# A change to a kernel

A Trainium2 kernel in Tile. Each change is traced through the code before it is run; then its result is given, and at the end why.

## The inputs

From the reference program:

~~~python
D_MODEL = 1024
BATCH = 1
SEQ = 256
DEPTH = 2
MLA_HEADS = 8
QK_NOPE_DIM = 64
QK_ROPE_DIM = 32
V_HEAD_DIM = 64
QK_HEAD_DIM = QK_NOPE_DIM + QK_ROPE_DIM
Q_LORA_RANK = D_MODEL // 4
KV_LORA_RANK = D_MODEL // 8
ROPE_BASE = 10000.0
Q_BLOCK = 128
LRU_WIDTH = D_MODEL // 2
LRU_HEADS = 8
LRU_HEAD_DIM = LRU_WIDTH // LRU_HEADS
CONV_WIDTH = 4
LRU_C = 8.0
IN_SPLITS = (Q_LORA_RANK, KV_LORA_RANK, QK_ROPE_DIM, LRU_WIDTH, LRU_WIDTH, D_MODEL, D_MODEL)
D_IN = sum(IN_SPLITS)
D_FF = 11 * D_MODEL // 4
N_EXPERTS = 8
TOP_K = 2
D_FF_EXPERT = 7 * D_MODEL // 2
MOE_BLOCK = 256
N_DENSE = (DEPTH + 1) // 2
N_MOE = DEPTH // 2
RMS_EPS = 1e-6
kernel_name = 'hybrid_mla_rglru_moe_block'
~~~

The reference program's inputs, by name, type and shape:

~~~text
x: float32 [1, 256, 1024]
positions: int32 [1, 256]
norm1_g: float32 [2, 1024]
w_in: float32 [2, 1024, 3488]
q_norm_g: float32 [2, 256]
w_uq: float32 [2, 256, 768]
kv_norm_g: float32 [2, 128]
w_ukv: float32 [2, 128, 1024]
qk_q_g: float32 [2, 96]
qk_k_g: float32 [2, 96]
w_up_attn: float32 [2, 512, 1024]
conv_w: float32 [2, 4, 512]
conv_b: float32 [2, 512]
w_rg: float32 [2, 8, 64, 64]
b_rg: float32 [2, 512]
w_ig: float32 [2, 8, 64, 64]
b_ig: float32 [2, 512]
lru_lambda: float32 [2, 512]
w_up_lru: float32 [2, 512, 1024]
w_o: float32 [2, 1024, 1024]
norm2_g: float32 [2, 1024]
ffn_w_gate: float32 [1, 1024, 2816]
ffn_w_up: float32 [1, 1024, 2816]
ffn_w_down: float32 [1, 2816, 1024]
moe_router: float32 [1, 1024, 8]
moe_w_gate: float32 [1, 8, 1024, 3584]
moe_w_up: float32 [1, 8, 1024, 3584]
moe_w_down: float32 [1, 8, 3584, 1024]
~~~

## The kernel

This version passes the check below. Parts that the changes do not touch are left out, as marked.

~~~python
import math
from contextlib import ExitStack
import concourse.bass as bass
import concourse.tile as tile
from concourse import mybir
from concourse.bass import ds
from concourse._compat import with_exitstack
from concourse.masks import make_identity
F32 = mybir.dt.float32
F32R = mybir.dt.float32r
BF16 = mybir.dt.bfloat16
I32 = mybir.dt.int32
U32 = mybir.dt.uint32
AF = mybir.ActivationFunctionType
OP = mybir.AluOpType
AX = mybir.AxisListType
PSUM = bass.MemoryType.PSUM
EPS = 1e-6
D, S, H = 1024, 256, 8
DB = D // 128
NOPE, ROPE, VD = 64, 32, 64
QD = NOPE + ROPE
QR, KVR = 256, 128
LW = 512
FF = 2816
# ... lines 26 to 32 stand in the diff
def f32(ap):
    return ap.bitcast(F32)
@with_exitstack
def trunk_kernel(ctx: ExitStack, tc: tile.TileContext, x, positions, norm1_g, w_in, q_norm_g, w_uq,
                 kv_norm_g, w_ukv, qk_q_g, qk_k_g, w_up_attn, conv_w, conv_b, w_rg, b_rg, w_ig, b_ig,
                 lru_lambda, w_up_lru, w_o, norm2_g, ffn_w_gate, ffn_w_up, ffn_w_down, moe_router,
                 moe_w_gate, moe_w_up, moe_w_down, out):
    nc = tc.nc
    V, A, PE, G, SP = nc.vector, nc.scalar, nc.tensor, nc.gpsimd, nc.sync
    DIN = w_in.shape[2]
    def pool(name, side=None, bufs=1, space=None):
        kw = dict(name=name, bufs=bufs, reuse_waits="tile")
# ... lines 45 to 50 left out
    psum = pool("psum", space=PSUM)
    hl = pool("hl", "left")
    rawA = pool("rawA", "left")
    raw_pools = [rawA]
    n_raw = [0]
    def bank(tag="mm", shape=(128, 512), name="bk"):
        t = psum.tile([128, 512], F32, name=name, tag=tag, bufs=4)
        return t
    def raw_tile(cols=4096):
        n_raw[0] += 1
        if len(raw_pools) > 1 and n_raw[0] % (NRAW_A + NRAW_B) >= NRAW_A:
            return raw_pools[1].tile([128, 4096], F32, name="raw", tag="rawB", bufs=NRAW_B)
        return rawA.tile([128, 4096], F32, name="raw", tag="rawA", bufs=NRAW_A)
    def load(src, offset, row, rows_of, cols):
        t = raw_tile()
# ... lines 66 to 72 stand in the diff
        lo = hl.tile([128, 1024], F32R, name="wl", tag="wl", bufs=NPIECE)
# ... lines 74 to 80 stand in the diff
        V.tensor_sub(lo, src, f32(hi))
    def mm3(o, l, r, start, stop, **kw):
        PE.matmul(o, l[0], r[0], start=start, stop=False, **kw)
        PE.matmul(o, l[0], r[1], start=False, stop=False, **kw)
        PE.matmul(o, l[1], r[0], start=False, stop=stop, **kw)
    xin = pool("xin", "right")
# ... lines 87 to 122 stand in the diff
        for i, ap in enumerate((qk_q_g, qk_k_g)):
            G.dma_start(grope[:, i], dram(ap, NOPE, [[0, 128], [QD, 2], [1, ROPE]]))
        pos_i = consts.tile([128, 2], I32, name="pos_i")
        G.dma_start(pos_i, dram(positions, 0, [[1, 128], [128, 2]]))
        import numpy as np
        inv = (np.float32(10000.0) ** (-np.arange(0, ROPE, 2, dtype=np.float32) / np.float32(ROPE))).astype(np.float32)
        invt = consts.tile([128, 16], F32, name="invt")
        for j in range(16):
            G.memset(invt[:, j:j + 1], float(inv[j]))
        pos_f = consts.tile([128, 2], F32, name="pos_f")
        V.tensor_copy(pos_f, pos_i)
        ang = consts.tile([128, 2, 2, 16], F32, name="ang")
        kk = consts.tile([128, 2, 2, 16], F32, name="kk")
        for t in range(2):
            for c in range(2):
                V.tensor_scalar(ang[:, t, c], invt, pos_f[:, t:t + 1], None, op0=OP.mult)
                V.tensor_scalar(kk[:, t, c], ang[:, t, c], 1.0 / (2 * math.pi), 0.25 if c == 0 else 0.0,
                                op0=OP.mult, op1=OP.add)
        V.tensor_scalar(kk, kk, 12582912.0, None, op0=OP.add)
        V.tensor_scalar(kk, kk, 12582912.0, None, op0=OP.subtract)
# ... lines 143 to 146 left out
        for c in (c1, c2, c3):
            V.scalar_tensor_tensor(ang, kk, -c, ang, op0=OP.mult, op1=OP.add)
        for t in range(2):
            V.tensor_scalar(ang[:, t, 0], ang[:, t, 0], math.pi / 2, None, op0=OP.add)
        V.tensor_scalar(ang, ang, 3.1415925, -3.1415925, op0=OP.min, op1=OP.max)
        cs = consts.tile([128, 2, 2, 16], F32, name="cs")
        A.activation(cs, ang, AF.Sin)
        for l in range(2):
            for i in range(2):
                rt = consts.tile([128, 2, 2, 2, 16], F32, name=f"rtab{l}{i}")
                for t in range(2):
                    g = grope[:, i, l].rearrange("p (h j) -> p h j", h=2)
                    V.tensor_tensor(rt[:, t], cs[:, t][:, :, None, :].to_broadcast([128, 2, 2, 16]),
                                    g[:, None].to_broadcast([128, 2, 2, 16]), op=OP.mult)
                cst["rtab", l, i] = rt
        gqk = consts.tile([128, 2], F32, name="gqk")
        V.memset(gqk, 1.0)
        V.tensor_mul(gqk[:NOPE], col("qg", 0, 2)[:NOPE], col("kg", 0, 2)[:NOPE])
        cmask = consts.tile([128, 128], F32, name="cmask")
        G.memset(cmask, 0.0)
        G.affine_select(out=cmask, in_=cmask, compare_op=OP.is_ge, fill=NEG, base=0, pattern=[[-1, 128]],
                        channel_multiplier=1)
        zr = consts.tile([128, 128], F32R, name="zr")
# ... lines 170 to 176 stand in the diff
        V.tensor_scalar(den, ex, 2.0, None, op0=OP.add)
        V.reciprocal(den, den)
        sv = consts.tile([128, 8], F32, name="sv")
        V.tensor_mul(sv, ex, den)
        s2 = consts.tile([128, 8], F32, name="s2")
        V.tensor_mul(s2, sv, sv)
        hr = consts.tile([128, 8], F32, name="hr")
        V.memset(hr, 2.0 / 17)
        for k in range(7, -1, -1):
            V.tensor_mul(hr, hr, s2)
            V.tensor_scalar(hr, hr, 2.0 / (2 * k + 1), None, op0=OP.add)
        V.tensor_mul(hr, hr, sv)
        nz = consts.tile([128, 8], F32, name="nz")
        V.tensor_scalar(nz, lam, -1.0, 0.0, op0=OP.mult, op1=OP.max)
        V.tensor_add(hr, hr, nz)
        lc = consts.tile([128, 3, 8], F32, name="lc")
        V.tensor_scalar(lc[:, 0], hr, -8.0, None, op0=OP.mult)
        V.tensor_scalar(lc[:, 1], hr, 8.0, None, op0=OP.mult)
        V.tensor_scalar(lc[:, 2], hr, -16.0, None, op0=OP.mult)
        cst.update(gqk=gqk, cmask=cmask, zr=zr, lc=lc)
    def rsqrt(pl, m, n, name):
        g = pl.tile([128, n], I32, name="rg_i", tag=f"rg_i{name}")
        y = f32(g)
        a = pl.tile([128, n], F32, name="rg_a", tag=f"rg_a{name}")
        V.tensor_scalar(g, m.bitcast(I32), 1, None, op0=OP.logical_shift_right)
        V.tensor_scalar(g, g, -1.0, float(0x5f3759df), op0=OP.mult, op1=OP.add)
        for k in range(3):
            G.tensor_mul(a, m, y)
            G.tensor_mul(a, a, y)
            G.tensor_scalar(a, a, -0.5, 1.5, op0=OP.mult, op1=OP.add)
            G.tensor_mul(m if k == 2 else y, y, a)
    class Norm:
        def __init__(self, pl, gname, l, bcast=True):
            self.g, self.l, self.pl, self.bcast = gname, l, pl, bcast
            self.h = (pl.tile([128, DB, S], F32R, name="hh", tag="hh"), pl.tile([128, DB, S], F32R, name="hlo", tag="hlo"))
            self.acc = pl.tile([128, S], F32, name="nacc", tag="nacc")
        def block(self, j):
            g = col(self.g, self.l * DB + j)
# ... lines 215 to 221 stand in the diff
            ps = bank(tag)
# ... lines 223 to 229 stand in the diff
                for t in range(2):
                    PE.transpose(pb[:, t * 128:(t + 1) * 128], self.rs[:, t:t + 1].to_broadcast([128, 128]), ident)
                self.rb = self.pl.tile([128, S], F32, name="rb", tag="rb")
                V.tensor_copy(self.rb, pb[:, :S])
    norm_pool = pool("norm", "left")
    def load_small(tile_, src, offset, row, rows_of, cols, eng=None):
        (eng or SP).dma_start(tile_, dram(src, offset, [[row, 128], [128 * row, rows_of], [1, cols]]))
    def mixer(l, norm, norm_out):
        mb = pool(f"mixB{l}", "left")
# ... lines 239 to 253 stand in the diff
                    mm3(a[:, :S], (ph[:, j], pl[:, j]), (hh[:, j], lo[:, j]), j == 0, j == DB - 1)
            if pair[0] == 0:
                norm.scales()
                rb = norm.rb
            for c, a in zip(pair, accs):
                if c == 288:
                    krT = ma.tile([128, S], F32, name="krT", tag="csq", bufs=3)
                    V.tensor_mul(krT, a[:, :S], rb)
                    continue
                b = c // 128
                V.tensor_mul(cq[:, b], a[:, :S], rb)
                sq = ma.tile([128, S], F32, name="csq", tag="csq", bufs=3)
                A.activation(sq, cq[:, b], AF.Square, scale=1.0 / 16 if b < 2 else 1.0)
                A.activation(cq[:, b], cq[:, b], AF.Copy, scale=col("qn", 2 * l + b) if b < 2 else col("kvn", l))
# ... lines 268 to 273 stand in the diff
        bd = []
        for w in (w_rg, w_ig):
            b = ma.tile([128, 4, 128], F32, name="bd", tag="bd", bufs=2)
            G.memset(b, 0.0)
            for s in range(2):
# ... lines 279 to 310 stand in the diff
            s4 = src.rearrange("p n (h j) -> p n h j", h=2)
            V.tensor_tensor(ra, s4, tab[:, None, 0].to_broadcast([128, n, 2, 16]), op=OP.mult)
# ... lines 313 to 343 stand in the diff
            ms = ma.tile([128, H], F32, name="msk", tag="msk", bufs=2)
# ... lines 345 to 397 stand in the diff
            V.tensor_reduce(mx[:, :n], ps, axis=AX.X, op=OP.max, negate=True)
            V.tensor_mul(mx[:, :n], mx[:, :n], fq[:, t, hs])
            p = ma.tile([128, n, nk], F32, name="p", tag="p", bufs=2)
# ... lines 401 to 445 stand in the diff
            for k in range(2):
                b = 2 * hb + k
                cw = [col("cw", l * 16 + i * 4 + b) for i in range(4)]
                V.tensor_scalar(xc[:, k], xl[:, b], cw[3], col("cb", l * 4 + b), op0=OP.mult, op1=OP.add)
                for i in range(3):
# ... lines 451 to 491 stand in the diff
        ml = mc.tile([128, DB, S], F32R, name="ml")
        if l == 1:
            raw_pools.append(pool("rawB", "right"))
        wb = load(w_up_lru, l * LW * D, D, 4, D)
        wa = load(w_up_attn, l * LW * D, D, 4, D)
        for j2 in range(4):
            c = slice(j2 * 256, (j2 + 1) * 256)
            bh, bl = split(wb[:, :, c])
            ah, al = split(wa[:, :, c])
            for jj in range(2):
                j = j2 * 2 + jj
                q = slice(jj * 128, (jj + 1) * 128)
                pb = bank()
                for k in range(4):
                    mm3(pb[:, :S], (bh[:, k, q], bl[:, k, q]), (yh[:, k], yl[:, k]), k == 0, k == 3)
                pa = bank()
                for k in range(4):
                    mm3(pa[:, :S], (ah[:, k, q], al[:, k, q]), (oh[:, k], ol[:, k]), k == 0, k == 3)
                V.tensor_mul(sgb[:, j], pb[:, :S], sgb[:, j])
                V.tensor_mul(sga[:, j], pa[:, :S], sga[:, j])
                V.tensor_add(sga[:, j], sga[:, j], sgb[:, j])
                split_act(mh[:, j], ml[:, j], sga[:, j])
        for n in range(2):
            w = load(w_o, l * D * D + n * CH, D, DB, CH)
            for b in range(4):
                ph, pl = split(w[:, :, b * 128:(b + 1) * 128])
                a = bank()
                for j in range(DB):
                    mm3(a[:, :S], (ph[:, j], pl[:, j]), (mh[:, j], ml[:, j]), j == 0, j == DB - 1)
                V.tensor_add(xT[:, n * 4 + b], xT[:, n * 4 + b], a[:, :S])
                norm_out.block(n * 4 + b)
        mc.release()
        mb.release()
    def ffn(l, norm, norm_out):
        fp = pool(f"ffn{l}", "left")
        base = (l // 2) * D * FF
        hh, lo = norm.h
        zr = cst["zr"]
        ya = [bank("at") for _ in range(4)]
        for k in range(4):
            PE.matmul(ya[k], zr, hh[:, 0:2].rearrange("p a b -> p (a b)"), start=True, stop=False,
                      skip_group_check=True)
        chunks = [(f0, min(CH, FF - f0)) for f0 in range(0, FF, CH)]
        def down(f0, n, ah, al):
            nb = n // 128
            w = load(ffn_w_down, base + f0 * D, D, nb, D)
            last = f0 + n == FF
            for k in range(4):
                ph, pl = split(w[:, :, k * 256:(k + 1) * 256])
                for jj in range(2):
                    q = slice(jj * 128, (jj + 1) * 128)
                    for f in range(nb):
                        mm3(ya[k][:, jj * S:(jj + 1) * S], (ph[:, f, q], pl[:, f, q]), (ah[:, f], al[:, f]), False,
                            last and jj == 1 and f == nb - 1, skip_group_check=True)
                if last:
                    for jj in range(2):
                        j = 2 * k + jj
                        V.tensor_add(xT[:, j], xT[:, j], ya[k][:, jj * S:(jj + 1) * S])
                        norm_out.block(j)
        prev = None
        for f0, n in chunks:
            wg = load(ffn_w_gate, base + f0, FF, DB, n)
            wu = load(ffn_w_up, base + f0, FF, DB, n)
            ah = fp.tile([128, 4, S], F32R, name="ah", tag="ah", bufs=2)
            al = fp.tile([128, 4, S], F32R, name="al", tag="al", bufs=2)
            for b in range(n // 128):
                ps = []
                for w in (wg, wu):
                    ph, pl = split(w[:, :, b * 128:(b + 1) * 128])
                    a = bank()
                    for j in range(DB):
                        mm3(a[:, :S], (ph[:, j], pl[:, j]), (hh[:, j], lo[:, j]), j == 0, j == DB - 1)
                    ps.append(a)
# ... lines 565 to 568 left out
                V.tensor_mul(s, ps[0][:, :S], norm.rb)
                V.tensor_mul(u, ps[1][:, :S], norm.rb)
                A.activation(s, s, AF.Silu)
                V.tensor_mul(s, s, u)
                split_act(ah[:, b], al[:, b], s)
# ... lines 574 to 577 left out
        fp.release()
    def moe(l, norm):
        i = l // 2
        mp = pool("moe", "left")
        g_bc = mp.tile([128, D], F32, name="g_bc", tag="ys")
# ... lines 583 to 586 left out
        G.iota(iota, pattern=[[1, 128]], base=0, channel_multiplier=0, allow_small_or_imprecise_dtypes=True)
        tri = mp.tile([128, 128], F32, name="tri")
        G.memset(tri, 1.0)
        G.affine_select(out=tri, in_=tri, compare_op=OP.is_gt, fill=0.0, base=0, pattern=[[1, 128]],
                        channel_multiplier=-1)
        hh, lo = norm.h
# ... lines 593 to 606 left out
        for j0 in range(0, DB, 4):
            for t in range(2):
                pt = bank("at")
# ... lines 610 to 635 left out
        pp = bank("at")
# ... lines 637 to 651 left out
        V.tensor_reduce(dsum, dl, axis=AX.X, op=OP.add)
# ... lines 653 to 693 left out
        def half(w_, e, f0, xgh, xgl):
            w = load(w_, GU + e * D * FE + f0, FE, DB, CH)
            a = bank()
            for j0 in range(0, DB, 2):
                ph, pl = split(w[:, j0:j0 + 2])
# ... lines 699 to 702 left out
        def turn(s, P=None):
            pt = bank("at")
# ... lines 705 to 715 left out
        def down(e, f0, ah, al, y):
            w = load(moe_w_down, DN + e * FE * D + f0 * D, D, 4, D)
            for b in range(4):
                ph, pl = split(w[:, b:b + 1])
# ... lines 720 to 723 left out
        def combine(y, CT):
# ... lines 725 to 727 left out
            for t in range(2):
                for n in range(2):
                    c = slice(n * 512, (n + 1) * 512)
                    po = bank("at")
                    PE.matmul(po, CT[:, t], ys[:, c], start=True, stop=True)
                    V.tensor_add(xk[:, t, c], xk[:, t, c], po)
        def overflow():
            longest = nc.values_load(cnt_i[0:1, 0:1], min_val=0, max_val=S)
            en = mp.tile([128, 1], F32, name="en")
            with tc.If(longest > 128):
                V.memset(en, 0.0)
                with tc.For_i(0, NE, 1) as e:
# ... lines 740 to 749 left out
                    for t in range(2):
                        V.tensor_scalar(P[:, t], iota, pe[:, 0, t:t + 1], None, op0=OP.is_equal)
                        V.tensor_scalar(C[:, t], iota, pe[:, 0, t:t + 1], pe[:, 1, t:t + 1], op0=OP.is_equal,
                                        op1=OP.mult)
                    xg = mp.tile([128, DB, 128], F32, name="xgo", tag="xg2")
                    for j0 in range(0, DB, 4):
                        pg = bank("at")
                        gather(pg, j0, P)
                        V.tensor_copy(xg[:, j0:j0 + 4], pg.rearrange("p (j s) -> p j s", j=4))
                    pc = bank("at")
                    for t in range(2):
                        PE.transpose(pc[:, t * 128:(t + 1) * 128], C[:, t], ident)
                    CT = mp.tile([128, 2, 128], F32, name="CT2", tag="CT", bufs=2)
                    V.tensor_copy(CT, pc[:, :256].rearrange("p (t q) -> p t q", t=2))
                    y = [bank("at") for _ in range(2)]
                    for f0 in chunks:
                        ps = []
                        for w_ in (moe_w_gate, moe_w_up):
                            w = raw_tile().rearrange("p (a b) -> p a b", a=DB)
                            SP.dma_start(w, w_[i, ds(e, 1), :, f0:f0 + CH].rearrange("o (a p) f -> p (o a) f", p=128))
                            a = bank()
                            for j in range(DB):
                                PE.matmul(a, xg[:, j], w[:, j], start=j == 0, stop=j == DB - 1)
                            ps.append(a)
                        s = mp.tile([128, CH], F32, name="s2", tag="s", bufs=3)
                        A.activation(s, ps[0], AF.Silu)
                        V.tensor_mul(s, s, ps[1])
                        pt = bank("at")
                        for b in range(4):
                            PE.transpose(pt[:, b * 128:(b + 1) * 128], s[:, b * 128:(b + 1) * 128], ident)
                        at = mp.tile([128, 4, 128], F32, name="at2", tag="ah", bufs=2)
                        V.tensor_copy(at, pt.rearrange("p (b q) -> p b q", b=4))
                        w = raw_tile().rearrange("p (a b) -> p a b", a=4)
                        SP.dma_start(w, moe_w_down[i, ds(e, 1), f0:f0 + CH].rearrange("o (a p) f -> p (o a) f", p=128))
                        for b in range(4):
                            for n in range(2):
                                PE.matmul(y[n], at[:, b], w[:, b, n * 512:(n + 1) * 512],
                                          start=f0 == 0 and b == 0, stop=f0 + CH == FE and b == 3)
                    combine(y, CT)
                    V.tensor_scalar(en, en, 1.0, None, op0=OP.add)
        def first_chunk():
            ps = []
            for w_ in (moe_w_gate, moe_w_up):
                w = load(w_, GU, FE, DB, CH)
                a = [bank() for _ in range(2)]
                for j0 in range(0, DB, 2):
                    ph, pl = split(w[:, j0:j0 + 2])
                    for t in range(2):
                        ts = slice(t * 128, (t + 1) * 128)
                        for j in range(2):
                            jj = j0 + j
                            mm3(a[t], (hh[:, jj, ts], lo[:, jj, ts]), (ph[:, j], pl[:, j]), jj == 0, jj == DB - 1)
                ps.append(a)
            acts = []
            for t in range(2):
                s = mp.tile([128, CH], F32, name="s", tag="s", bufs=3)
                A.activation(s, ps[0][t], AF.Silu, scale=ss[:, t:t + 1])
                V.scalar_tensor_tensor(s, ps[1][t], ss[:, t:t + 1], s, op0=OP.mult, op1=OP.mult)
                acts.append(s)
# ... lines 809 to 817 left out
        def finish(pe, pf, a):
            nonlocal y
            if pf == 0:
                y = [bank("at") for _ in range(2)]
            down(pe, pf, *a, y)
            if pf + CH == FE:
                combine(y, xg[pe][2])
        y = None
        for e, f0 in steps:
            xgh, xgl, _ = xg[e]
# ... lines 828 to 830 left out
            s = mp.tile([128, CH], F32, name="s", tag="s", bufs=3)
            A.activation(s, pg, AF.Silu)
            V.tensor_mul(s, s, pu)
            finish(prev[0], prev[1], a)
            prev = (e, f0, s)
            if f0 == 3 * CH and e + 1 < NE:
                xg.append(dispatch(e + 1))
        finish(prev[0], prev[1], turn(prev[2]))
        overflow()
        for t in range(2):
            SP.dma_start(dram(out, t * 128 * D, [[D, 128], [1, D]]), xk[:, t])
        raw_pools.pop().release()
        mp.release()
# ... lines 844 to 849 stand in the diff
    ffn(0, n1, n2)
    n3 = Norm(norm_pool, "n2", 1, bcast=False)
    mixer(1, n2, n3)
    moe(1, n3)
    norm_pool.release()
    rawA.release()
    hl.release()
    psum.release()
    consts.release()
_INS = ['x', 'positions', 'norm1_g', 'w_in', 'q_norm_g', 'w_uq', 'kv_norm_g', 'w_ukv', 'qk_q_g', 'qk_k_g',
        'w_up_attn', 'conv_w', 'conv_b', 'w_rg', 'b_rg', 'w_ig', 'b_ig', 'lru_lambda', 'w_up_lru', 'w_o',
        'norm2_g', 'ffn_w_gate', 'ffn_w_up', 'ffn_w_down', 'moe_router', 'moe_w_gate', 'moe_w_up',
        'moe_w_down']
_OUTS = [((1, 256, 1024), 'float32')]
def kernel(**inputs):
# ... lines 865 to 871 left out
    for name in _INS:
        a = _np.ascontiguousarray(inputs[name])
        arrays[f"in_{name}_dram"] = a
        args.append(nc.dram_tensor(f"in_{name}_dram", a.shape, _mybir.dt.from_np(a.dtype), kind="ExternalInput").ap())
    for i, (shape, dtype) in enumerate(_OUTS):
        dt = _mybir.dt.from_np(_np.dtype(dtype))
        args.append(nc.dram_tensor(f"out_{i}_dram", shape, dt, kind="ExternalOutput").ap())
# ... lines 879 to 882 left out
~~~

## The check

Each version is built for the chip and then run in the instruction-level simulator with its race detector on. The run must end, and the outputs must be finite and agree with the reference within bounds. A version can fail by a data race, a semaphore race, a deadlock, NaN or inf, wrong values, a read of memory that it has not written, or a refusal by the build. The simulator fills memory that was never written with NaN and refuses most reads of bytes that still belong to an earlier tile. Tile gives a tile its slot at its first write; tiles of one tag take their slots in the order in which the code first writes them, while other ready work may be reordered; a deadlock over slots is found when the kernel is built.

## Change 1, to the kernel above

~~~diff
--- before.py
+++ after.py
@@ -26,7 +26,9 @@
 NE, FE = 8, 3584
 CH = 512
 NRAW_A, NRAW_B, NPIECE = 2, 3, 4
-MIX_PRI = 1
+AHEAD, POOL_MIX = 3, 3
+START = (("inner", 0), ("k0", 1), ("q0", 1), ("l0", 4), ("k1", 5), ("q1", 5), ("l1", 8), ("a00", 9), ("a01", 10),
+         ("a10", 11), ("a11", 12), ("a12", 13), ("a13", 14), ("y0", 12), ("y1", 16))
 NEG = -1.0e30
 def dram(ap, offset, pattern):
     return bass.AP(tensor=ap.tensor, offset=ap.offset + offset, ap=pattern)
@@ -66,7 +68,8 @@
         v = t[:, :rows_of * cols].rearrange("p (a b) -> p a b", a=rows_of)
         SP.dma_start(v, dram(src, offset, [[row, 128], [128 * row, rows_of], [1, cols]]))
         return v
-    def split(view, out=None):
+    n_split = [0]
+    def split(view, pool_every=0):
         a, b = view.shape[1], view.shape[2]
         assert a * b <= 1024
         hi = hl.tile([128, 1024], F32R, name="wh", tag="wh", bufs=NPIECE)
@@ -74,7 +77,9 @@
         hv = hi[:, :a * b].rearrange("p (a b) -> p a b", a=a)
         lv = lo[:, :a * b].rearrange("p (a b) -> p a b", a=a)
         A.activation(hv, view, AF.Copy)
-        V.tensor_sub(lv, view, f32(hv))
+        n_split[0] += 1
+        eng = G if pool_every and n_split[0] % pool_every == 0 else V
+        eng.tensor_sub(lv, view, f32(hv))
         return hv, lv
     def split_act(hi, lo, src):
         A.activation(hi, src, AF.Copy)
@@ -87,36 +92,37 @@
     xt = xin.tile([128, 2, D], F32, name="xt")
     for t in range(2):
         SP.dma_start(xt[:, t, :], dram(x, t * 128 * D, [[D, 128], [1, D]]))
-    rows = xin.tile([128, 128], F32, name="rows")
-    V.memset(rows, 0.0)
     ident = consts.tile([128, 128], F32, name="ident")
     make_identity(nc, ident)
     ones = consts.tile([128, 128], F32, name="ones")
     V.memset(ones, 1.0)
     R0 = {}
-    r = 0
-    for name, ap, n, w in (("n1", norm1_g, 16, 128), ("n2", norm2_g, 16, 128), ("qn", q_norm_g, 4, 128),
-                           ("kvn", kv_norm_g, 2, 128), ("cb", conv_b, 8, 128), ("br", b_rg, 8, 128),
-                           ("bi", b_ig, 8, 128), ("lam", lru_lambda, 8, 128), ("cw", conv_w, 32, 128),
-                           ("qg", qk_q_g, 2, QD), ("kg", qk_k_g, 2, QD)):
-        R0[name] = r
-        A.dma_start(rows[r:r + n, :w], dram(ap, 0, [[w, n], [1, w]]))
-        r += n
     par = consts.tile([128, 128], F32, name="par")
+    def param_rows(entries, eng):
+        rows = f32(hl.tile([128, 1024], F32R, name="rows", tag="wh", bufs=NPIECE))[:, :128]
+        V.memset(rows, 0.0)
+        r = r0 = len(R0) * 16
+        for name, ap, n, w in entries:
+            R0[name] = r
+            eng.dma_start(rows[r:r + n, :w], dram(ap, 0, [[w, n], [1, w]]))
+            r += n
+        pp = bank("at")
+        PE.transpose(pp[:, :128], rows, ident)
+        A.activation(par[:, r0:r], pp[:, r0:r], AF.Copy)
     def col(name, i, n=1):
         return par[:, R0[name] + i:R0[name] + i + n]
-    pp = bank("at")
-    PE.transpose(pp[:, :128], rows, ident)
-    V.tensor_copy(par, pp[:, :128])
+    param_rows((("n1", norm1_g, 16, 128),), A)
     xT = consts.tile([128, DB, S], F32, name="xT")
-    for j0 in range(0, DB, 2):
-        pt = bank("at")
-        for j in range(2):
-            for t in range(2):
-                PE.transpose(pt[:, j * S + t * 128:j * S + (t + 1) * 128],
-                             xt[:, t, (j0 + j) * 128:(j0 + j + 1) * 128], ident)
-        V.tensor_copy(xT[:, j0:j0 + 2], pt.rearrange("p (j q) -> p j q", j=2))
-    xin.release()
+    for t in range(2):
+        for j0 in range(0, DB, 4):
+            pt = bank("at")
+            for j in range(4):
+                PE.transpose(pt[:, j * 128:(j + 1) * 128], xt[:, t, (j0 + j) * 128:(j0 + j + 1) * 128], ident)
+            V.tensor_copy(xT[:, j0:j0 + 4, t * 128:(t + 1) * 128], pt.rearrange("p (j q) -> p j q", j=4))
+    def more_parameters():
+        param_rows((("n2", norm2_g, 16, 128), ("qn", q_norm_g, 4, 128), ("kvn", kv_norm_g, 2, 128),
+                    ("cb", conv_b, 8, 128), ("br", b_rg, 8, 128), ("bi", b_ig, 8, 128), ("lam", lru_lambda, 8, 128),
+                    ("cw", conv_w, 32, 128), ("qg", qk_q_g, 2, QD), ("kg", qk_k_g, 2, QD)), A)
     cst = {}
     def late_constants():
         grope = consts.tile([128, 2, 2, ROPE], F32, name="grope")
@@ -170,7 +176,7 @@
         V.memset(f32(zr), 0.0)
         lam = col("lam", 0, 8)
         ab = consts.tile([128, 8], F32, name="ab")
-        A.activation(ab, lam, AF.Abs)
+        V.scalar_tensor_tensor(ab, lam, -1.0, lam, op0=OP.mult, op1=OP.max)
         ex = consts.tile([128, 8], F32, name="ex")
         A.activation(ex, ab, AF.Exp, scale=-1.0)
         den = consts.tile([128, 8], F32, name="den")
@@ -215,7 +221,7 @@
             A.activation(self.h[0][:, j], xT[:, j], AF.Copy, scale=g)
             V.scalar_tensor_tensor(self.h[1][:, j], xT[:, j], g, f32(self.h[0][:, j]), op0=OP.mult, op1=OP.subtract)
             sq = self.pl.tile([128, S], F32, name="nsq", tag="nsq", bufs=2) if j else self.acc
-            A.activation(sq, xT[:, j], AF.Square, scale=D ** -0.5)
+            G.tensor_mul(sq, xT[:, j], xT[:, j])
             if j:
                 G.tensor_add(self.acc, self.acc, sq)
         def scales(self, tag="at"):
@@ -223,7 +229,7 @@
             for t in range(2):
                 PE.matmul(ps[:, t:t + 1], self.acc[:, t * 128:(t + 1) * 128], ones[:, :1], start=True, stop=True)
             self.rs = self.pl.tile([128, 2], F32, name="rs", tag="rs")
-            V.tensor_scalar(self.rs, ps[:, :2], EPS, None, op0=OP.add)
+            V.tensor_scalar(self.rs, ps[:, :2], 1.0 / D, EPS, op0=OP.mult, op1=OP.add)
             rsqrt(self.pl, self.rs, 2, "n")
             if self.bcast:
                 pb = bank(tag)
@@ -239,15 +245,20 @@
         ma = pool(f"mixA{l}", "right")
         wbase = l * D * DIN
         hh, lo = norm.h
-        t0 = load(w_in, wbase, DIN, DB, 416)
+        t0 = raw_tile()
+        t0a = t0[:, :2048].rearrange("p (a b) -> p a b", a=DB)
+        t0b = t0[:, 2048:3328].rearrange("p (a b) -> p a b", a=DB)
+        SP.dma_start(t0a, dram(w_in, wbase, [[DIN, 128], [128 * DIN, DB], [1, 256]]))
+        SP.dma_start(t0b, dram(w_in, wbase + 256, [[DIN, 128], [128 * DIN, DB], [1, 160]]))
+        if not cst:
+            more_parameters()
         wuq = ma.tile([128, 2, H * QD], F32, name="wuq")
-        load_small(wuq, w_uq, l * QR * H * QD, H * QD, 2, H * QD)
         wukv = ma.tile([128, 1, D], F32, name="wukv")
-        load_small(wukv, w_ukv, l * KVR * D, D, 1, D)
         cq = ma.tile([128, 3, S], F32, name="cq")
         sqs = []
         for pair in ((0, 128), (256, 288)):
-            pcs = [split(t0[:, :, c:c + 128]) for c in pair]
+            src = t0a if pair[0] == 0 else t0b
+            pcs = [split(src[:, :, c - pair[0]:c - pair[0] + 128]) for c in pair]
             accs = [bank() for _ in pair]
             for j in range(DB):
                 for (ph, pl), a in zip(pcs, accs):
@@ -268,6 +279,8 @@
                 sqs.append(sq)
                 if b == 1:
                     G.tensor_add(sqs[0], sqs[0], sqs[1])
+        load_small(wuq, w_uq, l * QR * H * QD, H * QD, 2, H * QD)
+        load_small(wukv, w_ukv, l * KVR * D, D, 1, D)
         if not cst:
             late_constants()
         lc, gqk, cmask = cst["lc"], cst["gqk"], cst["cmask"]
@@ -279,32 +292,6 @@
                 G.dma_start(b[64 * s:64 * s + 64, :, 64 * s:64 * s + 64],
                             dram(w, (l * 8 + s) * 64 * 64, [[64, 64], [2 * 64 * 64, 4], [1, 64]]))
             bd.append(b)
-        st = bank("at")
-        for t in range(2):
-            PE.matmul(st[:, 2 + t:3 + t], sqs[2][:, t * 128:(t + 1) * 128], ones[:, :1], start=True, stop=True)
-            PE.matmul(st[:, t:t + 1], sqs[0][:, t * 128:(t + 1) * 128], ones[:, :1], start=True, stop=True)
-        mc2 = ma.tile([128, 2, 2], F32, name="mc2")
-        mcf = mc2.rearrange("p a t -> p (a t)")
-        V.tensor_scalar(mcf[:, :2], st[:, :2], EPS, None, op0=OP.add)
-        V.tensor_scalar(mcf[:, 2:], st[:, 2:4], 1.0 / KVR, EPS, op0=OP.mult, op1=OP.add)
-        skv = ma.tile([128, 2], F32, name="skv")
-        V.tensor_copy(skv, mcf[:, 2:])
-        rsqrt(ma, skv, 2, "s")
-        pk = bank("at")
-        for t in range(2):
-            PE.transpose(pk[:, t * 128:(t + 1) * 128], krT[:, t * 128:(t + 1) * 128], ident)
-        kr = pk[:, :256].rearrange("p (t c) -> p t c", t=2)[:, :, 96:]
-        krs = ma.tile([128, 2, ROPE], F32, name="krs")
-        V.tensor_copy(krs, kr)
-        krq = ma.tile([128, 2], F32, name="krq")
-        krj = ma.tile([128, ROPE], F32, name="krj")
-        for t in range(2):
-            A.activation(krj, krs[:, t], AF.Square, scale=QD ** -0.5, accum_out=krq[:, t:t + 1])
-        kc = ma.tile([128, 2, 2], F32, name="kc")
-        V.tensor_scalar(kc[:, 0], mc2[:, 0], EPS, None, op0=OP.mult)
-        V.scalar_tensor_tensor(kc[:, 1], krq, EPS, mc2[:, 1], op0=OP.add, op1=OP.mult)
-        rtk = ma.tile([128, 2], F32, name="rtk")
-        V.tensor_mul(rtk, mc2[:, 1], skv)
         def rope(dst, src, tab, n):
             ra = ma.tile([128, n, 2, 16], F32, name="ra", tag=f"ra{n}")
             rb = ma.tile([128, n, 2, 16], F32, name="rb", tag=f"rb{n}")
@@ -313,31 +300,50 @@
             V.tensor_tensor(rb, s4, tab[:, None, 1].to_broadcast([128, n, 2, 16]), op=OP.mult)
             V.tensor_sub(dst[:, :, :16], ra[:, :, 0], rb[:, :, 1])
             V.tensor_add(dst[:, :, 16:], ra[:, :, 1], rb[:, :, 0])
+        mc2 = ma.tile([128, 2, 2], F32, name="mc2")
+        skv = ma.tile([128, 2], F32, name="skv")
+        krs = ma.tile([128, 2, ROPE], F32, name="krs")
         krr = ma.tile([128, 2, ROPE], F32, name="krr")
-        for t in range(2):
-            rope(krr[:, t:t + 1], krs[:, t:t + 1], cst["rtab", l, 1][:, t], 1)
+        kc = ma.tile([128, 2, 2], F32, name="kc")
+        rtk = ma.tile([128, 2], F32, name="rtk")
+        vt = ma.tile([128, 2, H, VD], F32, name="vt")
+        qT = ma.tile([128, H, S], F32, name="qT")
+        kT = ma.tile([128, H, S], F32, name="kT")
+        fq = ma.tile([128, 2, H], F32, name="fq")
+        sums = ma.tile([128, 2, H], F32, name="sums")
         xl = ma.tile([128, 4, S], F32, name="xl")
         gel = ma.tile([128, 4, S], F32, name="gel")
         sga = mb.tile([128, DB, S], F32, name="sga")
         sgb = mb.tile([128, DB, S], F32, name="sgb")
-        def proj_chunk(i, dst, fn, pri):
-            w = load(w_in, wbase + 416 + CH * i, DIN, DB, CH)
-            for b in range(4):
-                with tc.high_priority(pri):
-                    ph, pl = split(w[:, :, b * 128:(b + 1) * 128])
-                a = bank()
-                for j in range(DB):
-                    mm3(a[:, :S], (ph[:, j], pl[:, j]), (hh[:, j], lo[:, j]), j == 0, j == DB - 1)
-                with tc.high_priority(pri):
-                    V.tensor_mul(dst[:, b], a[:, :S], rb)
-            if fn:
-                A.activation(dst, dst, fn)
-        vt = ma.tile([128, 2, H, VD], F32, name="vt")
         oh = mb.tile([128, 4, S], F32R, name="oh")
         ol = mb.tile([128, 4, S], F32R, name="ol")
-        qT = ma.tile([128, H, S], F32, name="qT")
-        kT = ma.tile([128, H, S], F32, name="kT")
-        fq = ma.tile([128, 2, H], F32, name="fq")
+        yh = mb.tile([128, 4, S], F32R, name="yh")
+        yl = mb.tile([128, 4, S], F32R, name="yl")
+        def inner():
+            st = bank("at")
+            for t in range(2):
+                PE.matmul(st[:, 2 + t:3 + t], sqs[2][:, t * 128:(t + 1) * 128], ones[:, :1], start=True, stop=True)
+                PE.matmul(st[:, t:t + 1], sqs[0][:, t * 128:(t + 1) * 128], ones[:, :1], start=True, stop=True)
+            mcf = mc2.rearrange("p a t -> p (a t)")
+            V.tensor_scalar(mcf[:, :2], st[:, :2], EPS, None, op0=OP.add)
+            V.tensor_scalar(mcf[:, 2:], st[:, 2:4], 1.0 / KVR, EPS, op0=OP.mult, op1=OP.add)
+            pk = bank("at")
+            for t in range(2):
+                PE.transpose(pk[:, t * 128:(t + 1) * 128], krT[:, t * 128:(t + 1) * 128], ident)
+            V.tensor_copy(krs, pk[:, :256].rearrange("p (t c) -> p t c", t=2)[:, :, 96:])
+            yield
+            krq = ma.tile([128, 2], F32, name="krq")
+            krj = ma.tile([128, ROPE], F32, name="krj")
+            for t in range(2):
+                A.activation(krj, krs[:, t], AF.Square, scale=QD ** -0.5, accum_out=krq[:, t:t + 1])
+            V.tensor_copy(skv, mcf[:, 2:])
+            rsqrt(ma, skv, 2, "s")
+            V.tensor_scalar(kc[:, 0], mc2[:, 0], EPS, None, op0=OP.mult)
+            V.scalar_tensor_tensor(kc[:, 1], krq, EPS, mc2[:, 1], op0=OP.add, op1=OP.mult)
+            yield
+            for t in range(2):
+                rope(krr[:, t:t + 1], krs[:, t:t + 1], cst["rtab", l, 1][:, t], 1)
+            V.tensor_mul(rtk, mc2[:, 1], skv)
         def keys(t):
             ts = slice(t * 128, (t + 1) * 128)
             pv = [bank("at") for _ in range(2)]
@@ -345,53 +351,67 @@
             for n in range(2):
                 PE.matmul(pv[n], cq[:, 2, ts], wukv[:, 0, n * 512:(n + 1) * 512], start=True, stop=True)
             v4 = [p.rearrange("p (h d) -> p h d", h=4) for p in pv]
+            yield
             for n in range(2):
                 sk = ma.tile([128, 4, NOPE], F32, name="sk", tag="sq", bufs=1)
                 A.activation(sk, v4[n][:, :, :NOPE], AF.Square, scale=QD ** -0.5)
                 V.tensor_reduce(ms[:, 4 * n:4 * n + 4], sk, axis=AX.X, op=OP.add)
             V.tensor_scalar(ms, ms, kc[:, 1, t:t + 1], None, op0=OP.add)
             rsqrt(ma, ms, H, "k")
+            for n in range(2):
+                A.activation(vt[:, t, 4 * n:4 * n + 4], v4[n][:, :, NOPE:], AF.Copy, scale=skv[:, t:t + 1])
+            yield
             rr = ma.tile([128, H], F32, name="rr", tag="rr", bufs=2)
             V.tensor_scalar(rr, ms, rtk[:, t:t + 1], None, op0=OP.mult)
             kn = ma.tile([128, H, QD], F32, name="kn", tag="kn")
             for n in range(2):
                 hs = slice(4 * n, 4 * n + 4)
-                A.activation(vt[:, t, hs], v4[n][:, :, NOPE:], AF.Copy, scale=skv[:, t:t + 1])
                 V.tensor_tensor(kn[:, hs, :NOPE], v4[n][:, :, :NOPE],
                                 ms[:, hs, None].to_broadcast([128, 4, NOPE]), op=OP.mult)
             V.tensor_tensor(kn[:, :, NOPE:], krr[:, t:t + 1].to_broadcast([128, H, ROPE]),
                             rr[:, :, None].to_broadcast([128, H, ROPE]), op=OP.mult)
+            yield
             for n in range(2):
                 pb = bank("at")
                 for h in range(4):
                     PE.transpose(pb[:QD, h * 128:(h + 1) * 128], kn[:, 4 * n + h], ident)
-                V.tensor_copy(kT[:QD, 4 * n:4 * n + 4, ts], pb[:QD].rearrange("p (h q) -> p h q", h=4))
+                A.activation(kT[:QD, 4 * n:4 * n + 4, ts], pb[:QD].rearrange("p (h q) -> p h q", h=4), AF.Copy)
         def queries(t):
             ts = slice(t * 128, (t + 1) * 128)
             qn = ma.tile([128, H, QD], F32, name="qn", tag="qn")
             ms = fq[:, t]
+            q4 = []
             for n in range(2):
-                hs = slice(4 * n, 4 * n + 4)
                 pq = bank("at")
                 for c in range(2):
                     PE.matmul(pq[:, :384], cq[:, c, ts], wuq[:, c, n * 384:(n + 1) * 384], start=c == 0, stop=c == 1)
-                q4 = pq[:, :384].rearrange("p (h d) -> p h d", h=4)
-                A.activation(qn[:, hs, :NOPE], q4[:, :, :NOPE], AF.Copy)
-                rope(qn[:, hs, NOPE:], q4[:, :, NOPE:], cst["rtab", l, 0][:, t], 4)
+                q4.append(pq[:, :384].rearrange("p (h d) -> p h d", h=4))
+            yield
+            for n in range(2):
+                hs = slice(4 * n, 4 * n + 4)
+                A.activation(qn[:, hs, :NOPE], q4[n][:, :, :NOPE], AF.Copy)
+                rope(qn[:, hs, NOPE:], q4[n][:, :, NOPE:], cst["rtab", l, 0][:, t], 4)
+            for n in range(2):
                 sq = ma.tile([128, 4, QD], F32, name="sq", tag="sq", bufs=1)
-                A.activation(sq, q4, AF.Square, scale=QD ** -0.5)
-                V.tensor_reduce(ms[:, hs], sq, axis=AX.X, op=OP.add)
+                A.activation(sq, q4[n], AF.Square, scale=QD ** -0.5)
+                V.tensor_reduce(ms[:, 4 * n:4 * n + 4], sq, axis=AX.X, op=OP.add)
+            V.tensor_scalar(ms, ms, kc[:, 0, t:t + 1], None, op0=OP.add)
+            rsqrt(ma, ms, H, "q")
+            yield
+            for n in range(2):
                 pa = bank("at")
                 for h in range(4):
                     PE.transpose(pa[:QD, h * 128:(h + 1) * 128], qn[:, 4 * n + h], ident)
-                A.activation(qT[:QD, hs, ts], pa[:QD].rearrange("p (h q) -> p h q", h=4), AF.Copy,
+                A.activation(qT[:QD, 4 * n:4 * n + 4, ts], pa[:QD].rearrange("p (h q) -> p h q", h=4), AF.Copy,
                              scale=gqk[:QD, l:l + 1])
-            V.tensor_scalar(ms, ms, kc[:, 0, t:t + 1], None, op0=OP.add)
-            rsqrt(ma, ms, H, "q")
             V.tensor_scalar(ms, ms, QD ** -0.5, None, op0=OP.mult)
-        sums = ma.tile([128, 2, H], F32, name="sums")
-        def softmax(ps, t, h0, n, nk):
+        def attend(t, h0):
+            nk, n = 128 * (t + 1), 4 if t == 0 else 2
             hs = slice(h0, h0 + n)
+            ps = bank("at").rearrange("p (h k) -> p h k", h=n)
+            for i in range(n):
+                PE.matmul(ps[:, i], qT[:QD, h0 + i, t * 128:(t + 1) * 128], kT[:QD, h0 + i, :nk], start=True, stop=True)
+            yield
             V.tensor_tensor(ps[:, :, nk - 128:], ps[:, :, nk - 128:],
                             cmask[:, None, :].to_broadcast([128, n, 128]), op=OP.add)
             mx = ma.tile([128, 4], F32, name="mx", tag="mx", bufs=3)
@@ -401,45 +421,36 @@
             for h in range(n):
                 A.activation(p[:, h], ps[:, h], AF.Exp, bias=mx[:, h:h + 1], scale=fq[:, t, h0 + h:h0 + h + 1],
                              accum_out=sums[:, t, h0 + h:h0 + h + 1])
-            return p
-        def attend(t, n):
-            nk, per = 128 * (t + 1), 4 if t == 0 else 2
+            yield
+            pT = bank("at")
+            pf = p.rearrange("p h k -> p (h k)")
+            for b in range(4):
+                PE.transpose(pT[:, b * 128:(b + 1) * 128], pf[:, b * 128:(b + 1) * 128], ident)
+            pTs = ma.tile([128, 4, 128], F32, name="pTs", tag="pTs", bufs=2)
+            A.activation(pTs, pT.rearrange("p (b q) -> p b q", b=4), AF.Copy)
+            yield
             po = bank("at")
-            for g in range(4 // per):
-                ps = bank("at")
-                psv = ps.rearrange("p (h k) -> p h k", h=per)
-                h0 = 4 * n + g * per
-                for i in range(per):
-                    PE.matmul(psv[:, i], qT[:QD, h0 + i, t * 128:(t + 1) * 128], kT[:QD, h0 + i, :nk],
-                              start=True, stop=True)
-                p = softmax(psv, t, h0, per, nk)
-                pT = bank("at")
-                pf = p.rearrange("p h k -> p (h k)")
-                for b in range(4):
-                    PE.transpose(pT[:, b * 128:(b + 1) * 128], pf[:, b * 128:(b + 1) * 128], ident)
-                pTs = ma.tile([128, 4, 128], F32, name="pTs", tag="pTs", bufs=2)
-                A.activation(pTs, pT.rearrange("p (b q) -> p b q", b=4), AF.Copy)
-                for i in range(per):
-                    h = g * per + i
-                    for kb in range(t + 1):
-                        PE.matmul(po[:, h * VD:(h + 1) * VD], pTs[:, i * (t + 1) + kb],
-                                  vt[:, kb, h0 + i], start=kb == 0, stop=kb == t)
+            for i in range(n):
+                for kb in range(t + 1):
+                    PE.matmul(po[:, i * VD:(i + 1) * VD], pTs[:, i * (t + 1) + kb], vt[:, kb, h0 + i],
+                              start=kb == 0, stop=kb == t)
             ri = ma.tile([128, 4], F32, name="ri", tag="ri", bufs=2)
-            V.reciprocal(ri, sums[:, t, 4 * n:4 * n + 4])
+            V.reciprocal(ri[:, :n], sums[:, t, hs])
             on = ma.tile([128, 256], F32, name="on", tag="on", bufs=1)
-            V.tensor_tensor(on.rearrange("p (h d) -> p h d", h=4),
-                            po[:, :256].rearrange("p (h d) -> p h d", h=4),
-                            ri[:, :, None].to_broadcast([128, 4, VD]), op=OP.mult)
+            V.tensor_tensor(on[:, :n * VD].rearrange("p (h d) -> p h d", h=n),
+                            po[:, :n * VD].rearrange("p (h d) -> p h d", h=n),
+                            ri[:, :n, None].to_broadcast([128, n, VD]), op=OP.mult)
+            yield
             pt = bank("at")
-            for b in range(2):
+            nb = n // 2
+            for b in range(nb):
                 PE.transpose(pt[:, b * 128:(b + 1) * 128], on[:, b * 128:(b + 1) * 128], ident)
-            split_act(oh[:, 2 * n:2 * n + 2, t * 128:(t + 1) * 128],
-                      ol[:, 2 * n:2 * n + 2, t * 128:(t + 1) * 128],
-                      pt[:, :256].rearrange("p (b q) -> p b q", b=2))
-        yh = mb.tile([128, 4, S], F32R, name="yh")
-        yl = mb.tile([128, 4, S], F32R, name="yl")
+            split_act(oh[:, h0 // 2:h0 // 2 + nb, t * 128:(t + 1) * 128],
+                      ol[:, h0 // 2:h0 // 2 + nb, t * 128:(t + 1) * 128],
+                      pt[:, :nb * 128].rearrange("p (b q) -> p b q", b=nb))
+        hs_ = {}
         def lru(hb):
-            xc = ma.tile([128, 2, S], F32, name="xc", tag="xc", bufs=2)
+            xc = hs_[hb] = ma.tile([128, 2, S], F32, name="xc", tag="xc", bufs=2)
             rg = ma.tile([128, 2, S], F32, name="rg", tag="rg", bufs=1)
             ig = ma.tile([128, 2, S], F32, name="ig", tag="ig", bufs=1)
             th = ma.tile([128, 2, S], F32, name="th", tag="th", bufs=1)
@@ -451,41 +462,74 @@
                     s = 3 - i
                     V.scalar_tensor_tensor(xc[:, k, s:], xl[:, b, :S - s], cw[i], xc[:, k, s:],
                                            op0=OP.mult, op1=OP.add)
+                yield
                 for i, (g, bias) in enumerate(((rg, "br"), (ig, "bi"))):
                     pg = bank()
                     PE.matmul(pg[:, :S], bd[i][:, b], xc[:, k], start=True, stop=True)
                     A.activation(g[:, k], pg[:, :S], AF.Sigmoid, bias=col(bias, l * 4 + b))
+            yield
             x2 = xl[:, 2 * hb:2 * hb + 2]
             for k in range(2):
                 i = l * 4 + 2 * hb + k
                 A.activation(th[:, k], rg[:, k], AF.Tanh, scale=lc[:, 1, i:i + 1])
                 A.activation(x2[:, k], rg[:, k], AF.Exp, scale=lc[:, 2, i:i + 1])
                 A.activation(rg[:, k], rg[:, k], AF.Exp, scale=lc[:, 0, i:i + 1])
+            yield
             V.scalar_tensor_tensor(th, x2, 1.0, th, op0=OP.add, op1=OP.mult)
+            V.tensor_mul(ig, ig, xc)
+            yield
             A.activation(th, th, AF.Sqrt)
-            V.tensor_mul(ig, ig, xc)
+            yield
             V.tensor_mul(th, th, ig)
             for k in range(2):
                 V.tensor_tensor_scan(xc[:, k], rg[:, k], th[:, k], 0.0, op0=OP.mult, op1=OP.add)
-            return xc
-        PRI = MIX_PRI
-        proj_chunk(0, xl, None, 1)
-        for t in range(2):
-            keys(t)
-            queries(t)
-        for t in range(2):
-            for n in range(2):
-                attend(t, n)
-        hs = [lru(hb) for hb in range(2)]
-        proj_chunk(1, gel, AF.Gelu_apprx_tanh, PRI)
-        for hb in range(2):
+        def lru_out(hb):
             g2 = gel[:, 2 * hb:2 * hb + 2]
-            V.tensor_mul(g2, g2, hs[hb])
+            V.tensor_mul(g2, g2, hs_[hb])
             split_act(yh[:, 2 * hb:2 * hb + 2], yl[:, 2 * hb:2 * hb + 2], g2)
-        for i in range(2):
-            proj_chunk(2 + i, sga[:, 4 * i:4 * i + 4], AF.Sigmoid, PRI)
-        for i in range(2):
-            proj_chunk(4 + i, sgb[:, 4 * i:4 * i + 4], AF.Sigmoid, PRI)
+            yield
+        starts = START
+        make = dict(inner=lambda: inner(), k0=lambda: keys(0), k1=lambda: keys(1), q0=lambda: queries(0),
+                    q1=lambda: queries(1), a00=lambda: attend(0, 0), a01=lambda: attend(0, 4),
+                    a10=lambda: attend(1, 0), a11=lambda: attend(1, 2), a12=lambda: attend(1, 4),
+                    a13=lambda: attend(1, 6), l0=lambda: lru(0), l1=lambda: lru(1), y0=lambda: lru_out(0),
+                    y1=lambda: lru_out(1))
+        active = []
+        def step(slot):
+            for k, v in starts:
+                if v == slot:
+                    active.append(make[k]())
+            for g in list(active):
+                if next(g, "end") == "end":
+                    active.remove(g)
+        blocks = [(i, b) for i in range(6) for b in range(4)]
+        ws, pcs = {}, {}
+        def prepare(k):
+            i, b = blocks[k]
+            if b == 0:
+                ws[i] = load(w_in, wbase + 416 + CH * i, DIN, DB, CH)
+            pcs[k] = split(ws[i][:, :, b * 128:(b + 1) * 128], POOL_MIX)
+        for k in range(AHEAD):
+            prepare(k)
+        for k, (i, b) in enumerate(blocks):
+            if k + AHEAD < len(blocks):
+                prepare(k + AHEAD)
+            ph, pl = pcs[k]
+            a = bank()
+            for j in range(DB):
+                mm3(a[:, :S], (ph[:, j], pl[:, j]), (hh[:, j], lo[:, j]), j == 0, j == DB - 1)
+            dst = xl[:, b] if i == 0 else gel[:, b] if i == 1 else (sga if i < 4 else sgb)[:, (i % 2) * 4 + b]
+            V.tensor_mul(dst, a[:, :S], rb)
+            if i == 1 and b == 3:
+                A.activation(gel, gel, AF.Gelu_apprx_tanh)
+            step(k)
+        k = len(blocks)
+        while active or any(v >= k for _, v in starts):
+            step(k)
+            k += 1
+        for g in (sgb, sga):
+            for i in range(2):
+                A.activation(g[:, 4 * i:4 * i + 4], g[:, 4 * i:4 * i + 4], AF.Sigmoid)
         ma.release()
         mc = pool(f"mixC{l}", "left")
         mh = mc.tile([128, DB, S], F32R, name="mh")
@@ -844,6 +888,7 @@
     n0 = Norm(norm_pool, "n1", 0)
     for j in range(DB):
         n0.block(j)
+    xin.release()
     n1 = Norm(norm_pool, "n2", 0)
     mixer(0, n0, n1)
     n2 = Norm(norm_pool, "n1", 1)
~~~

### Trace

1. Hunks in order.
   - Constants: `AHEAD`, `POOL_MIX`, `START`.
   - `split`: low parts may go to GpSimd, tag "wl".
   - Start-up: `rows` moves from `xin` to tag "wh", written in two calls; `par` is filled in two column ranges; `xT` is filled by t, then by groups of 4 blocks.
   - `ab` moves to VectorE.
   - `Norm`: squares on GpSimd, 1/D moved into `scales`.
   - `t0` is loaded in two DMAs; the `wuq` and `wukv` loads move later.
   - Keys, queries, attention and LRU become generators stepped between projection blocks ("at" and "mm" banks, bufs=1 tags in `ma`).
   - Sigmoids move to the end of the loop; `xin.release()` moves after the `n0` blocks.

2. Do the rows in `param_rows` agree with `R0`? First call: `len(R0)` is 0, n1 takes rows 0-15, and `par[:, 0:16]` is written. Second call: `len(R0)` is 1, so r0=16; n2 16-31, qn 32-35, kvn 36-37, cb 38-45, br 46-53, bi 54-61, lam 62-69, cw 70-101, qg 102-103, kg 104-105. `par[:, 16:106]` is written. The full 128x128 transpose reads rows that no DMA fills, but `V.memset(rows, 0.0)` covers them. Tile orders memset, DMA and transpose by tile access.

3. Is any column read before its write? `n0.block` reads n1 only. `more_parameters()` runs under `if not cst` before the pair loop, whose first reads are `col("qn", ...)` and `col("kvn", l)`. `cst` is still empty at the second `if not cst`, so `late_constants` runs too and reads lam, qg and kg after their write. n2 is first read in `norm_out.block`, near the mixer's end. No early read.

4. `xT`: t=0, j0=0 puts blocks 0-3 into 4x128 columns of one bank; t=1, j0=4 is the last, blocks 4-7, into columns 128:256. All 8x256 columns are filled. `xt` is 8 KiB and is released before `mixA` takes the right side.

5. Norm: earlier `(x * D**-0.5)**2` summed plus EPS; now the sum of x² times `1.0 / D` plus `EPS`. It is the same value up to rounding. `G.tensor_mul(sq, xT[:, j], xT[:, j])` has SBUF operands only. At j=0 `sq` is `self.acc`, so `acc` is written before the first add. `max(-lam, lam)` is |lam|.

6. `t0`: 8x256=2048 columns, then 8x160=1280, ending at 3328, inside 4096. For pair (256, 288) the slices of `t0b` are 0:128 and 32:160, which are source columns 256:384 and 288:416. This matches the old slices.

7. The low part on GpSimd: view, `f32(hv)` and `lv` are all in SBUF, so the rule that GpSimd cannot reach PSUM is not touched. The output dtype F32R is that of the VectorE form. The Trainium skill does not state a rule on F32R outputs from GpSimd, so a little risk stays.

8. Do "wh"/"wl" (4) and raw (2) run dry? Blocks 0, 1, 2 are prepared first; at k=0 block 3 takes the fourth slot; at k=1 block 4 takes block 0's slot, whose matmuls were written at k=0. At k=20 block 23 is prepared, and later trips prepare none. Raw: w0 is next to t0; w1 at k=1 waits for t0, already split; w2 at k=5 waits for w0, whose last split was at k=0. No cycle. The 24 blocks write xl (i=0), gel (1), sga 0-3 and 4-7 (2, 3), sgb (4, 5), as before.

9. "at" has 4 banks. Can generators hold more across yields? Step 0: `st` and `pk` end within the segment. Step 1: k0 takes two for `pv`, q0 two for `pq`: exactly four. Step 2 allocates none, and q0 finishes reading `q4` there. Step 3: k0 reads `v4` for the last time, then q0 takes two for `pa`. Step 4: k0's two `pb`. Steps 5-8 repeat this for t=1. From step 9 each attend holds only `ps` across a yield; `pT`, `po` and `pt` are used up in their own segments. At step 12: a00 `po`, a01 `pT`, a11 `ps`, while a10 reads its own `ps`. The limit of four holds.

10. Are inputs ready at each step? `kc` and `skv` come in inner's second segment (step 1), read by k0 and q0 at step 2. `krr` and `rtk` come at step 2, with inner first in `active`, and are read at step 3. a00 at 9 needs k0 (done 4) and q0 (done 3); a10 at 11 needs k1 (done 8) and q1 (done 7). l0 at 4 reads all of `xl`, written at k=0..3. y0 at 12 follows `gel` (k=7) and l0's scan (step 10); y1 at 16 follows l1's scan (step 14).

11. Single buffers: `kn` is written at step 3 and read at 4, next written at 7. `on`: a00 writes at 12 and transposes at 13 before a01 writes, since a00 stands earlier in `active`. `p` and `pTs` have two slots and one-step lifetimes. `sq` is used up at once. `xc` has two slots for two calls.

12. l0 and l1 overlap. l0 runs steps 4-10; l1 starts at 8. `rg` and `ig` have bufs=1. l1's first write, `A.activation(g[:, k], pg[:, :S], AF.Sigmoid, ...)`, is written at step 9, before l0's last reads at step 10: `V.tensor_mul(th, th, ig)` and the scan on `rg`. Does this close a cycle? In strict program order it could: at k=10 the ScalarE copy of block 13 follows the stalled Sigmoid, and when that split's subtraction is on VectorE it precedes l0's scan there. But Tile gives the slot at first write and lets other ready work pass, so that copy need not wait behind the Sigmoid. l0's remaining work depends on its own `th`, `rg`, `ig` and `xc` only, all written by step 9 without l1. The stalled gates hold two of four "mm" banks, `pg` for rg and for ig; l0 needs no further bank and blocks run on the other two. The dependency graph has no cycle. `th` of l1 is first written at step 11, after l0 has ended.

13. Attention arithmetic: t=1 has n=2, nk=256, so `p` is 512 wide and `pTs[:, i * 2 + kb]` picks the right blocks. `oh` indices h0//2 are 0:2 and 2:4 for t=0, and 0, 1, 2, 3 for t=1: all filled. In `po` each head's group stops before the next one starts, so the clearing of accumulate bits over the bank, which the Trainium skill's PSUM page describes, harms no open sum.

14. LRU in place: l0's `x2` overwrites `xl` blocks 0-1 after both convolutions; l1 reads blocks 2-3. `ig * xc` comes before the scan overwrites `xc`. The Sigmoids on sgb and sga run after all 24 blocks.

15. No fault was followed to the end. The riskiest access is l1's write of `rg` at step 9 with one slot; it is closed by the scan `V.tensor_tensor_scan(xc[:, k], rg[:, k], ...)`, which needs nothing from l1. If anything fails, a build-time slot deadlock there is the likeliest. The forecast is a pass.

Verdict before the run: it passes the check (chance of passing: 77 in 100).

### Result

The version passed the check.

## Why change 1 passed

A near version deadlocked:

~~~text
DeadlockException: Deadlock detected!
Tile qn_767 (needed by I-831, InstActivation from kernel.py::393) is waiting for a slot of tag 'qn' (without tag= or offset=, a tile's tag is its name) of pool 'mixA0' (bufs=1); all of that tag's slots are held by qn_614.
Tile kn_887 (needed by I-888, InstTensorTensor from kernel.py::370) is waiting for a slot of tag 'kn' (without tag= or offset=, a tile's tag is its name) of pool 'mixA0' (bufs=1); all of that tag's slots are held by kn_717.
Tile bk_804 (needed by I-805, InstMatmult from kernel.py::378) is waiting for a slot of tag 'at' of pool 'psum' (bufs=4); all of that tag's slots are held by bk_680, bk_681, bk_768, bk_771.
[cut]
~~~

From that version to this one:

~~~diff
--- before.py
+++ after.py
@@ -28,6 +28,6 @@
 NRAW_A, NRAW_B, NPIECE = 2, 3, 4
 AHEAD, POOL_MIX = 3, 3
-START = (("inner", 0), ("k0", 0), ("q0", 1), ("k1", 2), ("q1", 3), ("l0", 4), ("l1", 6), ("a00", 7), ("a01", 8),
-         ("a10", 9), ("a11", 10), ("a12", 11), ("a13", 12), ("y0", 13), ("y1", 15))
+START = (("inner", 0), ("k0", 1), ("q0", 1), ("l0", 4), ("k1", 5), ("q1", 5), ("l1", 8), ("a00", 9), ("a01", 10),
+         ("a10", 11), ("a11", 12), ("a12", 13), ("a13", 14), ("y0", 12), ("y1", 16))
 NEG = -1.0e30
 def dram(ap, offset, pattern):
@@ -359,5 +359,4 @@
             V.tensor_scalar(ms, ms, kc[:, 1, t:t + 1], None, op0=OP.add)
             rsqrt(ma, ms, H, "k")
-            yield
             for n in range(2):
                 A.activation(vt[:, t, 4 * n:4 * n + 4], v4[n][:, :, NOPE:], AF.Copy, scale=skv[:, t:t + 1])
@@ -393,5 +392,4 @@
                 A.activation(qn[:, hs, :NOPE], q4[n][:, :, :NOPE], AF.Copy)
                 rope(qn[:, hs, NOPE:], q4[n][:, :, NOPE:], cst["rtab", l, 0][:, t], 4)
-            yield
             for n in range(2):
                 sq = ma.tile([128, 4, QD], F32, name="sq", tag="sq", bufs=1)
@@ -420,5 +418,4 @@
             V.tensor_reduce(mx[:, :n], ps, axis=AX.X, op=OP.max, negate=True)
             V.tensor_mul(mx[:, :n], mx[:, :n], fq[:, t, hs])
-            yield
             p = ma.tile([128, n, nk], F32, name="p", tag="p", bufs=2)
             for h in range(n):
@@ -438,5 +435,4 @@
                     PE.matmul(po[:, i * VD:(i + 1) * VD], pTs[:, i * (t + 1) + kb], vt[:, kb, h0 + i],
                               start=kb == 0, stop=kb == t)
-            yield
             ri = ma.tile([128, 4], F32, name="ri", tag="ri", bufs=2)
             V.reciprocal(ri[:, :n], sums[:, t, hs])
~~~

The likeliest place to break was the key and query generators: `pv` and `pq` stay in the four "at" banks across yields, while `kn` and `qn` have one slot each. The line that keeps this right is `("k0", 1), ("q0", 1)` with `("k1", 5), ("q1", 5)`. k0 now runs steps 1 to 4 and q0 steps 1 to 3, so the banks of t=0 are used up and `kn` and `qn` are free before t=1 takes any.

The near version started k0, q0, k1 and q1 at 0, 1, 2 and 3, with one more yield in each. By code order, bk_680 and bk_681 are likely k1's `pv`, and bk_768 and bk_771 q1's `pq`. bk_804 is likely k0's first `pb`, at step 4. It waits for one of those four banks.

k1's pair is freed only after kn_887 is written, but kn_887 waits for kn_717, which k0's `pb` transposes must read. q1's pair waits likewise on qn_767, which waits for qn_614; its reader, q0's `pa` transpose, asks for its bank after `pb`. That is a closed cycle.

The rule: one tag's slots go out in the order of first writes, as the task says, and a slot is kept until its tile's last use, read or write, is done.

On a chip. No chip run of this version is shown, and a pass in the simulator leaves that open.

The trace in hindsight. Step 9 decided it: four banks at step 1, none taken at step 2, and `pa` taken at step 3 after k0's last read of `v4`. Step 11 closes `kn` (written at 3, read at 4, next written at 7) but leaves out `qn`, which the message names; it is written at 2, transposed at 3 and next written at 6.

Step 10 is false in "l0 at 4 reads all of `xl`": with `b = 2 * hb + k`, l0 reads blocks 0 and 1 only.

The pass settles step 12's doubt about l1's `rg`, which rested on Tile's reordering, and step 7's about the F32R output from GpSimd, both for build and simulator only.

To carry over. When generators that hold PSUM banks across yields are interleaved, list for each step which one holds every slot of the shared tag and of each bufs=1 tag, and check that the earlier generator can get its next bank without the later one moving on.
